# A change to a kernel

A Trainium2 kernel in Tile for eight cores. Each change is traced through the code before it is run; then its result is given, and at the end why.

## The inputs

From the reference program:

~~~python
D_MODEL = 1024
BATCH = 1
SEQ = 2048
DEPTH = 1
CHUNK = 64
CONV_CH = 512
CONV_HEADS = 8
CONV_WIDTH = 31
SSM_CH = 512
SSM_GROUP_CH = 16
SSM_GROUPS = SSM_CH // SSM_GROUP_CH
SSM_STATE = 64
D_MIX = CONV_CH + SSM_CH
D_IN = 2 * CONV_CH + SSM_CH
N_EXPERTS = 64
TOP_K = 8
N_ROUTE_GROUPS = 8
TOPK_ROUTE_GROUPS = 4
D_EXPERT = 256
ROUTED_SCALE = 2.5
MOE_BLOCK = 128
NORM_EPS = 1e-6
kernel_name = 'hymba_conformer_s5_moe_block'
_drawn_inputs = setup_float32
def setup_float32(seed: int = 0) -> dict:
    key = jax.random.key(0)
    ks = iter(jax.random.split(key, 40))
    f32 = jnp.float32
    def nrm(shape, scale):
        return jax.random.normal(next(ks), shape, f32) * scale
    def gain(shape):
        return 1.0 + nrm(shape, 0.05)
    L = DEPTH
    G, P, H = SSM_GROUPS, SSM_STATE, SSM_GROUP_CH
    inp = {}
    inp['x'] = nrm((BATCH, SEQ, D_MODEL), 1.0)
    inp['c'] = nrm((BATCH, D_MODEL), 1.0)
    inp['w_ada'] = nrm((L, D_MODEL, 6 * D_MODEL), D_MODEL ** -0.5)
    inp['b_ada'] = nrm((L, 6 * D_MODEL), 0.02)
    inp['g_pre_mix'] = gain((L, D_MODEL))
    inp['g_post_mix'] = gain((L, D_MODEL))
    inp['w_in'] = nrm((L, D_MODEL, D_IN), D_MODEL ** -0.5)
    inp['conv_w'] = nrm((L, CONV_WIDTH, 1, CONV_CH), CONV_WIDTH ** -0.5)
    inp['conv_b'] = nrm((L, CONV_CH), 0.02)
    inp['conv_ln_g'] = gain((L, CONV_CH))
    inp['conv_ln_b'] = nrm((L, CONV_CH), 0.02)
    inp['ssm_a_re'] = -0.5 + nrm((L, G, P), 0.01)
    inp['ssm_a_im'] = jnp.broadcast_to(jnp.pi * jnp.arange(P, dtype=f32), (L, G, P)) + nrm((L, G, P), 0.01)
    inp['ssm_log_dt'] = jax.random.uniform(next(ks), (L, G), f32, minval=math.log(0.001), maxval=math.log(0.1))
    inp['ssm_b_re'] = nrm((L, G, P, H), (2 * H) ** -0.5)
    inp['ssm_b_im'] = nrm((L, G, P, H), (2 * H) ** -0.5)
    inp['ssm_c_re'] = nrm((L, G, H, P), (2 * P) ** -0.5)
    inp['ssm_c_im'] = nrm((L, G, H, P), (2 * P) ** -0.5)
    inp['ssm_d'] = nrm((L, SSM_CH), 1.0)
    inp['ssm_w_glu'] = nrm((L, SSM_CH, SSM_CH), SSM_CH ** -0.5)
    inp['ssm_b_glu'] = nrm((L, SSM_CH), 0.02)
    inp['g_out_conv'] = gain((L, CONV_CH))
    inp['g_out_ssm'] = gain((L, SSM_CH))
    inp['w_out'] = nrm((L, D_MIX, D_MODEL), D_MIX ** -0.5)
    inp['g_pre_ffn'] = gain((L, D_MODEL))
    inp['g_post_ffn'] = gain((L, D_MODEL))
    inp['w_router'] = nrm((L, D_MODEL, N_EXPERTS), D_MODEL ** -0.5)
    inp['b_router'] = nrm((L, N_EXPERTS), 0.01)
    inp['we_gate'] = nrm((L, N_EXPERTS, D_MODEL, D_EXPERT), D_MODEL ** -0.5)
    inp['we_up'] = nrm((L, N_EXPERTS, D_MODEL, D_EXPERT), D_MODEL ** -0.5)
    inp['we_down'] = nrm((L, N_EXPERTS, D_EXPERT, D_MODEL), D_EXPERT ** -0.5)
    inp['ws_gate'] = nrm((L, D_MODEL, D_EXPERT), D_MODEL ** -0.5)
    inp['ws_up'] = nrm((L, D_MODEL, D_EXPERT), D_MODEL ** -0.5)
    inp['ws_down'] = nrm((L, D_EXPERT, D_MODEL), D_EXPERT ** -0.5)
    return inp
def setup_float32(seed=0):
    import zlib
    import numpy as np
    out = dict(_drawn_inputs(seed))
    spreads = {}
    factors = {'ssm_a_re': 5.791, 'ssm_b_glu': 2.85}
    for name, (base, spread) in spreads.items():
        noise = np.random.default_rng([zlib.crc32(name.encode()), seed]).standard_normal(out[name].shape)
        drawn = base * np.exp(spread * noise) if base else spread * noise
        out[name] = __import__('jax').numpy.asarray(drawn.astype(out[name].dtype))
    for name, factor in factors.items():
        out[name] = (out[name] * factor).astype(out[name].dtype)
    return out
def setup_inputs():
    return {k: jnp.asarray(v).astype(jnp.bfloat16) for k, v in setup_float32(0).items()}
~~~

## The kernel

This version passes the check below. Parts that the changes do not touch are left out, as marked.

~~~python
import math
import numpy as np
from concourse import bass, mybir
from concourse.libnrt import PhysicalAddress, get_dma_mask_from_physical, logical_to_physical_core_id
F32 = mybir.dt.float32
F16 = mybir.dt.float16
BF = mybir.dt.bfloat16
I32 = mybir.dt.int32
ACT = mybir.ActivationFunctionType
ALU = mybir.AluOpType
AX = mybir.AxisListType
ALL8 = [list(range(8))]
# ... lines 13 to 24 left out
        "ssm_c_im": (None, CORES, None, None),
        "ssm_d": (None, CORES),
    }
class Mem:
    def __init__(self, pool, cap):
        self.pool, self.cap, self.used, self.slots, self.ph, self.n = pool, cap, [], {}, (0, 0), 0
        self.top = 0
    def place(self, size, ph):
# ... lines 33 to 38 stand in the diff
        return off
    def fit(self, size, ph, off):
        for o, z, p in sorted(u for u in self.used if u[2][0] <= ph[1] and ph[0] <= u[2][1]):
            if o - off >= size:
                break
            off = max(off, o + z)
        return off
    def reserve(self, name, size, off, ph):
        self.slots[name] = ([off], size, [0])
        self.used.append((off, size, ph))
    def hold(self, name, size, ph, bufs=1):
        self.slots[name] = ([self.place(size, ph) for _ in range(bufs)], size, [0])
    def tile(self, shape, dt, name, ph=None, tag=None, bufs=1):
        size = int(np.prod(shape[1:])) * (4 if dt in (F32, I32) else 2)
        size = -(-size // 32) * 32
        ph = ph or self.ph
        key = tag or name
        if key not in self.slots:
            self.slots[key] = ([self.place(size, ph) for _ in range(bufs)], size, [0])
        offs, sz, cnt = self.slots[key]
        assert size <= sz, key
        off = offs[cnt[0] % len(offs)]
        cnt[0] += 1
        self.n += 1
        return self.pool.tile(shape, dt, name="%s_%d" % (name, self.n), offset=off)
class View:
    def __init__(self, mem):
        self.mem, self.ph = mem, (0, 2)
    def tile(self, shape, dt, name, ph=None, tag=None, bufs=1):
        return self.mem.tile(shape, dt, name, ph or self.ph, tag, bufs)
def make_consts(nc, pool):
# ... lines 70 to 84 left out
    c["last"] = nc.vector.tensor_copy(sel8[:], ident[0:8, 0:8].unsqueeze(2).to_broadcast([8, 8, 128]))
# ... lines 86 to 90 left out
    c.update(ones=ones, ident=ident, ident16=ident16, identb=identb, ones16=ones16, mean16=mean16)
    return c
def kernel(tc, ins, outs):
    nc = tc.nc
    pid = nc.partition_id()
    V, S, G, T = nc.vector, nc.scalar, nc.gpsimd, nc.tensor
    with tc.sbuf_pool(name="sb", bufs=1) as sb, \
            tc.psum_pool(name="ps", bufs=1) as ps, \
            tc.tile_pool(name="dr", bufs=1, space=bass.MemoryType.DRAM) as dr:
        keep = Mem(sb, 192 * 1024)
# ... lines 101 to 107 stand in the diff
            keep.hold(name, size, ph, bufs)
        C = make_consts(nc, keep)
        x2 = keep.tile([128, 2, 1024], F32, name="x2", ph=(2, 5))
        h2 = keep.tile([128, 2, 1024], F16, name="h2", ph=(2, 3.1))
        C["yacc"] = dr.tile([2176, 1024], BF, name="yacc")
        mixer(tc, nc, pid, ins, C, keep, ps, dr, x2, h2)
        moe(tc, nc, pid, ins, outs, C, keep, ps, dr, x2, h2)
def rsq(nc, out, ss, n, tmp, first=None):
    V = nc.vector
    t, u = tmp[:, 0], tmp[:, 1]
    (first or V).tensor_scalar(t, ss, 1.0 / n, EPS, op0=ALU.mult, op1=ALU.add)
    V.tensor_scalar(u.bitcast(I32), t.bitcast(I32), 1, None, op0=ALU.arith_shift_right)
    V.tensor_scalar(t, t, 0.5, None, op0=ALU.mult)
    V.tensor_scalar(out.bitcast(I32), u.bitcast(I32), -1.0, 1597463007.0, op0=ALU.mult, op1=ALU.add)
    for _ in range(2):
        V.tensor_tensor(u, out, out, op=ALU.mult)
        V.tensor_tensor(u, u, t, op=ALU.mult)
        V.scalar_tensor_tensor(out, u, 1.5, out, op0=ALU.subtract, op1=ALU.mult)
class After:
    def __init__(self, tc, eng, first):
        self.tc, self.eng, self.first = tc, eng, first
    def __getattr__(self, name):
        f = getattr(self.eng, name)
        def call(*args, **kw):
            r = f(*args, **kw)
            self.tc.add_manual_dep(r.ins, self.first.ins.name,
                                   mybir.DependencyInfo(mybir.DependencyClass.NoSync, mybir.DependencyReason.DATA), reason="order")
            return r
        return call
def mm(ps, name="mm"):
    return ps.tile([128, 512], F32, name=name, tag="mm", bufs=6)
def mm16(ps):
    return ps.tile([128, 1024], F16, name="mmh", tag="mm", bufs=6)
def load_perm(nc, t, src):
    for r in range(8):
        nc.sync.dma_start(t[16 * r:16 * r + 16, :], src[64 * r:64 * r + 64].rearrange("(g h) -> h g", h=16),
                            allow_slow_non_contiguous=True)
def mixer(tc, nc, pid, ins, C, keep, ps, dr, x2, h2):
    V, S, G, T = nc.vector, nc.scalar, nc.gpsimd, nc.tensor
    P = View(keep)
    P.ph = (0, 2)
    TWO_PI = 6.2831850
    MAGIC = 12582912.0
    id16, idb = C["ident16"], C["identb"]
# ... lines 152 to 189 left out
    for i, nm in enumerate(["conv_b", "conv_ln_g", "conv_ln_b", "g_out_conv"]):
        D(vec[4 * i:4 * i + 4, :], ins[nm][0, :].rearrange("(k p) -> k p", p=128))
    vmask = P.tile([128, 1], F32, name="vmask", ph=(0, 0.8))
    C["rank"] = keep.tile([128, 1], F32, name="rank", ph=(0, 4))
    D(C["rank"][:], C["rank_d"][bass.ds(pid, 1), :, :].rearrange("a p o -> (a p) o"))
    D(vmask[:], C["mask_d"][bass.ds(pid, 1), :, :].rearrange("a p o -> (a p) o"))
    identE = P.tile([128, 128, 32], BF, name="identE", ph=(0, 1))
    ie = G.tensor_copy(identE[:], idb[:].unsqueeze(2).to_broadcast([128, 128, 32]))
    GE = After(tc, G, ie)
    pA = P.tile([8, 128], BF, name="pA", ph=(0, 1))
    for hf in range(2):
# ... lines 201 to 204 left out
    ptb = ps.tile([128, 1024], BF, name="ptb", tag="trb", bufs=2)
    for j in range(4):
        tl_ = T.transpose(ptb[:, 32 + 32 * j:63 + 32 * j], cw[:, 128 * j:128 * j + 128], idb[0:31, 0:31])
# ... lines 208 to 224 left out
    pta, ptc = mm(ps), mm(ps)
# ... lines 226 to 231 left out
    mall = keep.tile([8, 768], F32, name="mall", ph=(0, 1))
# ... lines 233 to 235 left out
    junk = P.tile([128, 1024], F16, name="junk")
    ss = P.tile([128, 4], F32, name="ss", ph=(0, 0.8))
    V.memset(ss[:], 1.0)
    S.activation(junk[:], x[:, 0, :], ACT.Square, accum_out=ss[:, 0:1])
    junk2 = P.tile([128, 1024], F16, name="junk2", ph=(0, 0.3))
    j2 = After(tc, V, C["last"]).scalar_tensor_tensor(junk2[:], x[:, 1, :], 1.0, x[:, 1, :], op0=ALU.mult, op1=ALU.mult, accum_out=ss[:, 1:2])
    S.activation(junk[0:32, :], xh[:], ACT.Square, accum_out=ss[0:32, 2:3])
# ... lines 243 to 245 left out
    xn = P.tile([128, 2, 1024], F16, name="xn", ph=(0, 0.8))
    xhn = P.tile([32, 1024], F16, name="xhn", ph=(0, 0.8))
    V.tensor_scalar(xn[:, 0, :], x[:, 0, :], rs[:, 0:1], None, op0=ALU.mult)
    V.tensor_scalar(xn[:, 1, :], x[:, 1, :], rs[:, 1:2], None, op0=ALU.mult)
    V.tensor_scalar(xhn[:], xh[:], rs[0:32, 2:3], None, op0=ALU.mult)
    px = []
    for k in range(8):
        if k % 3 == 0:
            pq = mm16(ps)
        px.append(pq[:, 288 * (k % 3):288 * (k % 3) + 288])
        for i in range(2):
            T.transpose(px[k][:, 128 * i:128 * i + 128], xn[:, i, 128 * k:128 * k + 128], id16[:])
        xl_ = T.transpose(px[k][:, 256:288], xhn[:, 128 * k:128 * k + 128], id16[0:32, 0:32])
# ... lines 259 to 262 left out
    ptb = ps.tile([128, 1024], BF, name="ptb", tag="trb", bufs=2)
    TD.transpose(ptb[:, 0:8], pA[:], idb[0:8, 0:8])
    TD.transpose(ptb[:, 8:12], ldtw[:], idb[0:4, 0:4])
# ... lines 266 to 273 left out
    for k in range(8):
        dst = wss[:, k, :, :].rearrange("p j (s h) -> p s j h", s=8)
        src = wins[:, k, :].rearrange("p (s j h) -> p s j h", s=8, j=4)
        if k % 2:
            wl = G.tensor_copy(dst, src)
        elif k % 4:
            S.copy(dst, src)
        else:
            VD.tensor_copy(dst, src)
    ptb = ps.tile([128, 1024], BF, name="ptb", tag="trb", bufs=2)
    T.transpose(ptb[:, 0:8], g1[:], idb[0:8, 0:8])
    T.transpose(ptb[:, 8:24], vec[:], idb[0:16, 0:16])
    g1c = P.tile([128, 8], F32, name="g1c", ph=(0, 0.8))
    V.tensor_copy(g1c[:], ptb[:, 0:8])
    vecs = keep.tile([128, 16], F32, name="vecs", ph=(0, 2))
# ... lines 289 to 300 left out
    ph = P.tile([128, 2, 4, 18], F32, name="ph", ph=(0, 0.9))
# ... lines 302 to 306 left out
    S.activation(ph[:], ph[:], ACT.Sin, scale=TWO_PI)
    mcol = keep.tile([128, 48], F32, name="mcol", ph=(0, 1))
# ... lines 309 to 320 left out
    for k in range(8):
        src = px[k][:, 0:256].rearrange("p (i n) -> p i n", i=2)
# ... lines 323 to 394 left out
    wo = P.tile([128, 8, 1024], BF, name="wo", ph=(0.5, 2))
# ... lines 396 to 404 left out
    gains = {}
# ... lines 406 to 409 left out
        gains[gname] = gb
# ... lines 411 to 433 left out
    pidle = mm(ps)
    TI = After(tc, T, C["vin"])
    for _ in range(8):
        TI.matmul(pidle[:], idb[:], wing[:, 0, 0:512], start=True, stop=True)
    ST = After(tc, S, ta)
    ptb = ps.tile([128, 1024], BF, name="ptb", tag="trb", bufs=2)
    T.transpose(ptb[:, 0:64], cin1[:], idb[0:64, 0:64])
    T.transpose(ptb[:, 64:128], cin2[:], idb[0:64, 0:64])
# ... lines 442 to 462 left out
    for nm, off in (("sin", 0.0), ("cos", 0.25)):
        t = P.tile([128, 4, 256], F32, name="tab_" + nm, ph=(0, 1))
        tr = P.tile([128, 4, 256], F32, name="tabr", ph=(0.5, 0.6))
        eng = chain if nm == "cos" else After(tc, G, wl)
        for g in range(4):
            eng.tensor_scalar(t[:, g, :], ic[:], f8[:, g:g + 1], off, op0=ALU.mult, op1=ALU.add)
        eng.tensor_scalar(tr[:], t[:], MAGIC, MAGIC, op0=ALU.add, op1=ALU.subtract)
        tl = eng.tensor_tensor(t[:], t[:], tr[:], op=ALU.subtract)
        sl = ST.activation(t[:], t[:], ACT.Sin, scale=TWO_PI)
        if nm == "cos":
# ... lines 473 to 475 left out
        trig[nm] = t
# ... lines 477 to 479 left out
    V.tensor_copy(Q[:, 112:128], id16[0:16, 0:16])
    Q8 = P.tile([16, 8, 16], BF, name="Q8", ph=(0, 1))
    V.tensor_copy(Q8[:], idb[0:16, 0:16].unsqueeze(1).to_broadcast([16, 8, 16]))
    dgs.append(diag(1, After(tc, G, r2l)))
    zv = zall[:].rearrange("h r g (c t) -> h t g r c", t=8)
    U = P.tile([128, 4, 256], F16, name="U", ph=(0.5, 1))
    for gp in range(2):
        pu = mm(ps)
# ... lines 488 to 490 left out
        ul = ST.copy(U[:, 2 * gp:2 * gp + 2, :].rearrange("p a b -> p (a b)"), pu[:])
    TU = After(tc, T, tu)
    pd = mm(ps)
# ... lines 494 to 498 left out
    pw = ps.tile([128, 1024], F16, name="ptr", tag="trb", bufs=2)
    for g in range(4):
        TU.transpose(pw[:, 128 * g:128 * g + 128], Vp[:, g, 0:8, :].rearrange("p a b -> p (a b)"), id16[:])
        TU.transpose(pw[:, 512 + 128 * g:640 + 128 * g], V2[:, g].rearrange("p a b -> p (a b)"), id16[:])
    S.copy(W1[:].rearrange("p a b -> p (a b)"), pw[:, 0:512])
    V.tensor_copy(W2[:].rearrange("p a b -> p (a b)"), pw[:, 512:1024])
    Tp = P.tile([128, 4, 128], F16, name="Tp", ph=(0.5, 1))
    ptp = mm(ps)
# ... lines 507 to 511 left out
    for g in range(4):
        V.scalar_tensor_tensor(Tp[:, g, :], C["ident"][:], dvec[:, g:g + 1], ptp[:, 128 * g:128 * g + 128], op0=ALU.mult, op1=ALU.add)
# ... lines 514 to 517 left out
    for gp in range(2):
        gs = slice(2 * gp, 2 * gp + 2)
        p1, p2 = mm(ps), mm(ps)
        for g in (2 * gp, 2 * gp + 1):
            o = 256 * (g % 2)
            T.matmul(p1[:, o:o + 256], W1[:, g, :], U[:, g, :], start=True, stop=True)
            pl2 = T.matmul(p2[:, o:o + 256], W2[:, g, :], U[:, g, :], start=True, stop=True)
# ... lines 525 to 536 left out
    C["wdn"] = wdn
# ... lines 538 to 545 left out
    def conv(j, dg, T, units=()):
# ... lines 547 to 555 left out
        pt = mm(ps)
# ... lines 557 to 560 left out
        if VTAPS[j]:
            C["yc"] = V.scalar_tensor_tensor(yc[:, j, :], pt[:, 0:256], vecs[:, j:j + 1], acc[:], op0=ALU.add, op1=ALU.add)
# ... lines 563 to 568 left out
    mhl = P.tile([8, 768], F16, name="mhl", ph=(1, 2))
    SR.copy(mhl[:], mall[:])
    gT = P.tile([64, 8, 256], F16, name="gT", ph=(1, 1))
    for k in range(2):
        py = mm(ps)
        ks = slice(128 * k, 128 * k + 128)
        for g in range(4):
            o = py[:, 128 * g:128 * g + 128]
            T.matmul(o, U[:, g, ks], Tp[:, g, :], start=True, stop=False)
# ... lines 578 to 581 left out
        pg = ps.tile([128, 1024], F16, name="ptr", tag="trb", bufs=2)
        for t in range(8):
            T.transpose(pg[0:64, 128 * t:128 * t + 128], Y[:, t].rearrange("c g h -> c (g h)"), id16[:])
        for hf in range(2):
            (S.copy if hf else V.tensor_copy)(gT[:, 4 * k + 2 * hf:4 * k + 2 * hf + 2, :].rearrange("p s (c t) -> p t s c", t=8),
                                              pg[0:64, :].rearrange("p (t s c) -> p t s c", t=8, s=4)[:, :, 2 * hf:2 * hf + 2, :])
    rows, units = {}, []
    def unit(t, gb, base, add1, hf):
        pt = mm(ps)
        o = base + 512 * hf
        done = 0
        while done < 512:
            r, f = divmod(o + done, 768)
            n = min(512 - done, 768 - f)
            T.matmul(pt[:, done:done + n], C["sel8"][:, r, :], mhl[:, f:f + n], start=True, stop=True)
            done += n
        sl = slice(512 * hf, 512 * hf + 512)
        if gb is not None:
            rt = P.tile([128, 512], F16, name="rt", ph=(1, 1), bufs=4)
            SR.activation(rt[:], pt[:], ACT.Copy, bias=add1)
            (After(tc, G, wl1) if base == 5120 else G).tensor_tensor(t[:, sl], rt[:], gb[:, sl], op=ALU.mult)
        else:
            SR.copy(t[:, sl], pt[:])
    for nm, base, gname, add1 in [("Gm", 2048, "g_post_mix", 0.0), ("A2", 4096, "g_pre_ffn", 1.0), ("B2", 3072, None, 0.0),
                                  ("Gf", 5120, "g_post_ffn", 0.0)]:
        rows[nm] = keep.tile([128, 1024], F16, name=nm, ph=(1, 5 if nm == "Gf" else 2))
        for hf in range(2):
            units.append((rows[nm], gains.get(gname), base, add1, hf))
    C.update(rows)
# ... lines 611 to 620 left out
    for j in (1, 2):
        if j > 1:
            dgs.append(diag(j, VX))
        conv(j, dgs[j][0], After(tc, T, rl2), units)
    dgs.append(diag(3, VX))
    b = P.tile([128, 4, 256], F16, name="b", ph=(1, 2))
    bgh = P.tile([128, 4], F32, name="bgh", ph=(1, 2))
    V.tensor_scalar(bgh[:], bg[:], 0.5, None, op0=ALU.mult)
# ... lines 629 to 635 stand in the diff
        pt = mm(ps)
        for g in range(4):
            T.matmul(pt[:, 0:256], wgp[:, g, j, :], gB[:, g, :], start=g == 0, stop=g == 3)
        sg = P.tile([128, 256], F32, name="sg", ph=(1, 1), tag="sg", bufs=4)
        th = S.activation(sg[:], pt[:, 0:256], ACT.Tanh, scale=0.5, bias=bgh[:, j:j + 1])
        V.scalar_tensor_tensor(b[:, j, :], sg[:], 1.0, gB[:, j, :], op0=ALU.add, op1=ALU.mult)
    epsc = P.tile([128, 1], F32, name="epsc2", ph=(1, 2))
    V.memset(epsc[:], EPS)
    warm = P.tile([128, 1], F32, name="warm0", ph=(1, 1))
    S1 = After(tc, S, th)
    S1.activation(warm[:], epsc[:], ACT.Sqrt)
    conv(3, dgs[3][0], After(tc, T, rl2), units)
    bs = P.tile([128, 4, 256], F16, name="bs", ph=(1, 2))
    VD = After(tc, V, C["yc"])
# ... lines 650 to 653 left out
    def sums(t):
        pss = ps.tile([128, 8], F32, name="pss", tag="mm", bufs=6)
        for i in range(2):
            for j in range(4):
                T.matmul(pss[:, i:i + 1], split(t, j, i), C["ones16"][:, 0:1], start=j == 0, stop=j == 3)
        return pss
    def part(t, i, hf, w0, TT):
        po = mm(ps)
        for j in range(4):
            TT.matmul(po[:], split(t, j, i), wo[:, w0 + j, 512 * hf:512 * hf + 512], start=j == 0, stop=j == 3)
        return po
    pm = mm(ps)
    for j in range(4):
        T.matmul(pm[:, 0:256], C["mean16"][:], yc[:, j, :], start=j == 0, stop=j == 3)
# ... lines 668 to 670 left out
    sq = P.tile([128, 4, 256], F16, name="sq", ph=(1, 1))
    for j in range(4):
        S.activation(sq[:, j, :], dd[:, j, :], ACT.Square)
    pss = sums(bsq)
    S1.activation(tq[:, 0, 2:4], pss[:, 0:2], ACT.Sqrt, scale=1.0 / 2048, bias=epsc[:])
    V.reciprocal(rab[:, 2:4], tq[:, 0, 2:4])
    def side(i, hf):
        po = part(bs, i, hf, 4, T)
# ... lines 679 to 684 stand in the diff
    sd = P.tile([128, 256], F32, name="sd", ph=(1, 1))
    rt_ = S1.activation(sd[:], pvv[:, 0:256], ACT.Sqrt, bias=epsc[:])
    S2 = After(tc, S, rt_)
    warm = P.tile([128, 1], F32, name="warm3", ph=(1, 1))
    S2.activation(warm[:], epsc[:], ACT.Silu)
    V.reciprocal(sd[:], sd[:])
    a = P.tile([128, 4, 256], F16, name="a", ph=(1, 2))
    asq = P.tile([128, 4, 256], F16, name="asq", ph=(1, 1))
    for j in range(4):
        dm = V.tensor_tensor(dd[:, j, :], dd[:, j, :], sd[:], op=ALU.mult)
        sl_ = S2.activation(a[:, j, :], dd[:, j, :], ACT.Silu, bias=vecs[:, 8 + j:9 + j], scale=vecs[:, 4 + j:5 + j])
    warm = P.tile([128, 1], F32, name="warm1", ph=(2, 2))
    SQ = After(tc, S, sl_)
    SQ.activation(warm[:], epsc[:], ACT.Sqrt)
# ... lines 699 to 706 left out
    SQ.activation(tq[:, 0, 0:2], pss[:, 0:2], ACT.Sqrt, scale=1.0 / 512, bias=epsc[:])
    V.reciprocal(rab[:, 0:2], tq[:, 0, 0:2])
    def fetch_gate_up(js, mark):
        G.tensor_copy(wgu[0:1, js[0]:js[-1] + 1, 0, 0:1], mark)
        G.tensor_copy(wgu[0:1, js[0]:js[-1] + 1, 0, 256:257], mark)
        for j in js:
            for q, nm in enumerate(("we_gate", "we_up")):
                nc.sync.dma_start(wgu[:, j, :, 256 * q:256 * q + 256], ins[nm][0, bass.ds(pid + 8 * j, 1), :, :].rearrange("a (k p) n -> p (a k) n", p=128))
    C["fetch"] = fetch_gate_up
    wgu = P.tile([128, 8, 8, 512], BF, name="wgu", ph=(2, 4))
    C["wgu"] = wgu
    mark = gB[0:1, 3, 254:255]
    wsg = P.tile([128, 8, 512], BF, name="wsg", ph=(2, 3.1))
    wr = P.tile([128, 8, 64], BF, name="wr", ph=(2, 3.1))
    br = P.tile([128, 64], BF, name="br", ph=(2, 3.1))
    for t in (wr, wsg):
        G.tensor_copy(t[0:1, 0, 0:1], mark)
    G.tensor_copy(br[0:1, 0:1], mark)
    G.tensor_copy(wsg[0:1, 0, 256:257], mark)
    nc.sync.dma_start(wr[:], ins["w_router"][0].rearrange("(k p) n -> p k n", p=128))
    nc.sync.dma_start(br[:], ins["b_router"][0, :].partition_broadcast(128))
    nc.sync.dma_start(wsg[:, :, 0:256], ins["ws_gate"][0].rearrange("(k p) n -> p k n", p=128))
    nc.sync.dma_start(wsg[:, :, 256:512], ins["ws_up"][0].rearrange("(k p) n -> p k n", p=128))
# ... lines 730 to 765 stand in the diff
SPILL = 5
EARLY = 4
PIECES = {4: (0, 1), **{b: (b - 3,) for b in range(5, 19)}}
def moe_consts(nc, C, P, G):
    V = nc.vector
    iv = P.tile([128, 16], I32, name="iv", ph=(3, 3.9))
    tokT = P.tile([128, 16], F16, name="tokT", ph=(3, 3.9))
    G.iota(iv[:].rearrange("p (r i) -> p r i", i=2), pattern=[[256, 8], [1, 2]], base=1, channel_multiplier=2)
    G.tensor_copy(tokT[:], iv[:])
    io128 = P.tile([128, 128], F16, name="io128", ph=(3, 3.9))
    G.iota(io128[:], pattern=[[1, 128]], base=0, channel_multiplier=0, allow_small_or_imprecise_dtypes=True)
    ltab = P.tile([128, 128, 2], F16, name="ltab", ph=(3, 3.9))
    G.tensor_scalar(ltab[:], io128[:].unsqueeze(2).to_broadcast([128, 128, 2]), 1.0, None, op0=ALU.add)
    btab = P.tile([128, 16, 128], F16, name="btab", ph=(3, 3.9))
    G.tensor_copy(btab[:], io128[:, 0:16].unsqueeze(2).to_broadcast([128, 16, 128]))
    tri = P.tile([128, 128], F16, name="tri", ph=(3, 3.9))
    G.affine_select(out=tri[:], in_=C["ones16"][:], pattern=[[1, 128]], compare_op=ALU.is_gt, fill=0.0, base=0, channel_multiplier=-1)
    G.tensor_scalar(tri[:], tri[:], 1.0, None, op0=ALU.subtract)
    d0 = P.tile([128, 8, 16], F32, name="d0", ph=(3, 3.9))
    V.memset(d0[:], 1.0)
    V.memset(d0[:, :, 0:1], 0.0)
    one8 = P.tile([128, 8], F32, name="one8", ph=(3, 4))
    V.memset(one8[:], 1.0)
    jm = P.tile([128, 8], F32, name="jm", ph=(3, 3.9))
    G.memset(jm[:], 1.0)
    G.affine_select(out=jm[:], in_=jm[:], pattern=[[-16, 8]], compare_op=ALU.is_ge, fill=0.0, base=0, channel_multiplier=1)
    G.affine_select(out=jm[:], in_=jm[:], pattern=[[16, 8]], compare_op=ALU.is_ge, fill=0.0, base=15, channel_multiplier=-1)
    pidx = P.tile([128, 1], I32, name="pidx", ph=(3, 3.9))
    G.iota(pidx[:], pattern=[[0, 1]], base=0, channel_multiplier=1)
    io72 = P.tile([128, NB], F32, name="io72", ph=(3, 3.9))
    G.iota(io72[:], pattern=[[1, NB]], base=0, channel_multiplier=0, allow_small_or_imprecise_dtypes=True)
    lidx = P.tile([128, 1], F32, name="lidx", ph=(3, 4))
    G.iota(lidx[:], pattern=[[0, 1]], base=2048, channel_multiplier=1, allow_small_or_imprecise_dtypes=True)
    lane0 = P.tile([128, 1], F32, name="lane0", ph=(3, 4))
    G.iota(lane0[:], pattern=[[0, 1]], base=0, channel_multiplier=1, allow_small_or_imprecise_dtypes=True)
    return tokT, io128, ltab, btab, tri, d0, one8, jm, pidx, io72, lidx, lane0
def moe(tc, nc, pid, ins, outs, C, keep, ps, dr, x2, h2):
    V, S, G, T = nc.vector, nc.scalar, nc.gpsimd, nc.tensor
    P = View(keep)
    P.ph = (3, 4)
    id16, idf, idb = C["ident16"], C["ident"], C["identb"]
    yacc, wgu, wdn = C["yacc"], C["wgu"], C["wdn"]
    wsg, wr, br = C["wsg"], C["wr"], C["br"]
    hall = dr.tile([2048, 1024], F16, name="hall")
# ... lines 810 to 832 stand in the diff
    for f in range(2):
        pgs, pus = mm(ps), mm(ps)
        for k in range(8):
            T.matmul(pgs[:, 0:256], wsg[:, k, 128 * f:128 * f + 128], h2T[:, k, :], start=k == 0, stop=k == 7)
        for k in range(8):
            T.matmul(pus[:, 0:256], wsg[:, k, 256 + 128 * f:384 + 128 * f], h2T[:, k, :], start=k == 0, stop=k == 7)
        sils = P.tile([128, 256], F32, name="sils%d" % f, ph=(3, 3.2))
        SK.activation(sils[:], pgs[:, 0:256], ACT.Silu)
        shared.append((sils, pus))
    bia = P.tile([128, 2, 64], F32, name="bia", ph=(3, 3.1))
    V.tensor_tensor(bia[:], score[:], br[:].unsqueeze(1).to_broadcast([128, 2, 64]), op=ALU.add)
# ... lines 844 to 863 left out
    for i in range(2):
        V.scalar_tensor_tensor(rep[:, i, :], score[:, i, :], 1.0, rep[:, i, :], op0=ALU.mult, op1=ALU.mult, accum_out=ssum[:, i:i + 1])
    V.tensor_scalar(ssum[:, 0:2], ssum[:, 0:2], 1e-20, None, op0=ALU.add)
    V.reciprocal(ssum[:, 2:4], ssum[:, 0:2])
    gate = P.tile([128, 2, 8, 8], F16, name="gate", ph=(3, 3.1))
    gT64 = P.tile([64, 2, 128], F16, name="gT64", ph=(3, 3.1))
    pg = ps.tile([128, 1024], F16, name="ptr", tag="trb", bufs=2)
    for i in range(2):
        gl_ = V.tensor_scalar(gate[:, i].rearrange("p q j -> p j q"), rep[:, i, :].rearrange("p (j q) -> p j q", j=8), ssum[:, 2 + i:3 + i], 2.5,
                        op0=ALU.mult, op1=ALU.mult)
# ... lines 874 to 879 stand in the diff
    hcol.__exit__(None, None, None)
    for f, (sils, pus) in enumerate(shared):
        After(tc, V, gl_).tensor_tensor(mTs[:, f, :], sils[:], pus[:, 0:256], op=ALU.mult)
    C["fetch"](range(4, 8), gall[0:1, 0, 0, 0:4].unsqueeze(2))
    VG = After(tc, V, gl_)
    VG.tensor_scalar(pidx[:], pidx[:], 15, None, op0=ALU.bitwise_and)
    bidx = P.tile([128, 1], F32, name="bidx", ph=(3, 3.9))
    VG.tensor_copy(bidx[:], pidx[:])
    pt = ps.tile([128, 1024], F16, name="ptr", tag="trb", bufs=2)
    for t in range(16):
        T.transpose(pt[:, 8 * t:8 * t + 8], gall[:, t // 2, t % 2, :], id16[0:8, 0:8])
# ... lines 891 to 894 left out
    pp = mm(ps)
    Mf = M[:].rearrange("p j t -> p (j t)")
    T.matmul(pp[:, 128:256], C["ones16"][:], Mf, start=True, stop=True)
    T.matmul(pp[:, 0:128], tri[:], Mf, start=True, stop=True)
    fj = lambda t: t[:].rearrange("p j t -> p (j t)")
    inc = P.tile([128, 8, 16], F32, name="inc", ph=(3, 3.9))
    V.tensor_tensor_scan(fj(inc), fj(d0), pp[:, 128:256], 0.0, op0=ALU.mult, op1=ALU.add)
# ... lines 902 to 915 left out
    G.tensor_copy(tokB[:], tokT[:].unsqueeze(1).to_broadcast([128, 8, 16]))
    b2 = V.tensor_tensor(B[:, 2], fj(bfl).unsqueeze(1).to_broadcast(sh), btab[:], op=ALU.is_equal)
# ... lines 918 to 920 left out
    ptab = mm(ps)
    sh4 = [128, 8, 128, 2]
    lane = lambda j: lf[:, j, :].rearrange("p (a c) -> p a c", c=2).unsqueeze(2).to_broadcast(sh4)
    lanes = ltab[:].unsqueeze(1).to_broadcast(sh4)
    As = {j: P.tile(sh4, F16, name="Ag%d" % j, ph=(3.2, 3.9)) for j in (6, 7)}
    G.tensor_tensor(As[7][:], lane(7), lanes, op=ALU.subtract)
    for t in range(16):
        S.activation(As[6][:, t // 2, :, t % 2], io128[:], ACT.Square, bias=nlf[:, t:t + 1])
    rl_ = S.activation(As[6][:], As[6][:], ACT.Relu, scale=-1.0, bias=1.0)
    After(tc, S, rl_).activation(As[7][:], As[7][:], ACT.Square)
    S.activation(As[7][:], As[7][:], ACT.Relu, scale=-1.0, bias=1.0)
# ... lines 932 to 948 left out
    V.tensor_tensor_scan(binc[:], one8[:], nb[:], 0.0, op0=ALU.mult, op1=ALU.add)
    bq = P.tile([128, 4], F32, name="bq", ph=(3, 3.9))
    jt = P.tile([128, 8], F32, name="jt", ph=(3, 3.9))
    V.scalar_tensor_tensor(jt[:], jm[:], 1.0, nb[:], op0=ALU.mult, op1=ALU.mult, accum_out=bq[:, 1:2])
    V.scalar_tensor_tensor(jt[:], jm[:], 1.0, binc[:], op0=ALU.mult, op1=ALU.mult, accum_out=bq[:, 2:3])
# ... lines 954 to 959 left out
    V.tensor_scalar(Sel[:], io72[:], bq[:, 2:3], None, op0=ALU.is_equal)
    tT = P.tile([128, 2, 128], F16, name="tT", ph=(3.2, 4))
    pt3 = ps.tile([128, 1024], F16, name="ptr", tag="trb", bufs=2)
    for v in range(2):
        T.transpose(pt3[:, 128 * v:128 * v + 128], tab[:, v].rearrange("p j b -> p (j b)"), id16[:])
    V.tensor_copy(tT[:].rearrange("p a b -> p (a b)"), pt3[:, 0:256])
    pf = mm(ps)
    for v in range(2):
        T.matmul(pf[:, OWN * v:OWN * v + OWN], tT[:, v, :], Sel[:, 0:OWN], start=True, stop=True)
    def slots(tok, gate, n, nm):
        ig = P.tile([128, n], I32, name="idg" + nm)
        V.tensor_scalar(ig[:], tok, 1.0, 0.0, op0=ALU.subtract, op1=ALU.max)
        gf = P.tile([128, n], F32, name="fl" + nm)
        S.copy(gf[:], gate)
        sf = P.tile([128, 2, n], F32, name="sf" + nm)
        si = P.tile([128, 2, n], I32, name="si" + nm)
        V.tensor_scalar(sf[:, 0, :], tok, 0.5, lidx[:, 0:1], op0=ALU.is_lt, op1=ALU.mult)
# ... lines 977 to 979 left out
        isc = P.tile([128, n], I32, name="ids" + nm)
        V.tensor_tensor(isc[:], sf[:, 0, :], sf[:, 1, :], op=ALU.add)
        return ig, gf, isc
    idg, fl, ids = slots(pf[:, 0:OWN], pf[:, OWN:2 * OWN], OWN, "_own")
    je = P.tile([1, OWN], F32, name="je", ph=(3.2, 3.9))
    V.memset(je[:], 0.0)
    for j in range(7):
        V.scalar_tensor_tensor(je[:], io72[0:1, 0:OWN], binc[0:1, j:j + 1], je[:], op0=ALU.is_ge, op1=ALU.add)
# ... lines 988 to 993 left out
    V.scalar_tensor_tensor(jt7[:, 0:7], binc[:, 0:7], lane0[:, 0:1], one8[:, 0:7], op0=ALU.is_le, op1=ALU.mult, accum_out=jr[:])
    V.scalar_tensor_tensor(brow[:, 256:257], jr[0:NB], 8.0, C["rank"][0:NB], op0=ALU.mult, op1=ALU.add)
# ... lines 996 to 999 left out
    P.ph = (4, 4.6)
# ... lines 1001 to 1004 left out
    def flip(xg):
        pq = ps.tile([128, 1024], F16, name="ptr", tag="trb", bufs=2)
        for k in range(8):
            T.transpose(pq[:, 128 * k:128 * k + 128], xg[:, 128 * k:128 * k + 128], id16[:])
        xT = P.tile([128, 1024], F16, name="xT", bufs=3)
        S.copy(xT[:, 0:512], pq[:, 0:512])
        V.tensor_copy(xT[:, 512:1024], pq[:, 512:1024])
# ... lines 1012 to 1015 left out
    def gate_up(xT, w, gate_ap):
        pgu = mm(ps)
# ... lines 1018 to 1024 left out
    def turn(m):
        pm = ps.tile([128, 1024], F16, name="ptr", tag="trb", bufs=2)
        for f in range(2):
            T.transpose(pm[:, 128 * f:128 * f + 128], m[:, 128 * f:128 * f + 128], id16[:])
# ... lines 1029 to 1032 left out
    def down(mT, w, ids_ap):
        ye = P.tile([128, 1024], BF, name="ye", bufs=3)
        for hf in range(2):
            po = mm(ps)
            for f in range(2):
                T.matmul(po[:], mT[:, 128 * f:128 * f + 128], w[1](f, hf), start=f == 0, stop=f == 1)
            ev = (S.copy, V.tensor_copy)[hf](ye[:, 512 * hf:512 * hf + 512], po[:])
            lastS.append(ev)
# ... lines 1041 to 1043 left out
    def share():
        pr = mm(ps)
        T.matmul(pr[0:NB, 0:256], Sel[:], tT[:].rearrange("p a b -> p (a b)"), start=True, stop=True)
        S.copy(brow[:, 0:256], pr[0:NB, 0:256])
# ... lines 1048 to 1052 left out
    def pick():
# ... lines 1054 to 1056 left out
        V.tensor_tensor_scan(cum[:], one8[0:32], sur[:], 0.0, op0=ALU.mult, op1=ALU.add)
# ... lines 1058 to 1060 left out
        V.scalar_tensor_tensor(g, lane0[0:32], 8.0, C["rank"][0:32], op0=ALU.mult, op1=ALU.add)
        V.scalar_tensor_tensor(t8[:], cum[:], g, one8[0:32], op0=ALU.is_le, op1=ALU.mult, accum_out=r)
        V.scalar_tensor_tensor(t8[:], cum[:], g, sur[:], op0=ALU.is_le, op1=ALU.mult, accum_out=lo)
        V.tensor_tensor(ok, g, cum[:, 7:8], op=ALU.is_lt)
        V.scalar_tensor_tensor(row, r, float(NB), g, op0=ALU.mult, op1=ALU.add)
        V.scalar_tensor_tensor(row, row, float(OWN - (NB - 1)), lo, op0=ALU.add, op1=ALU.subtract)
        V.tensor_tensor(row, row, ok, op=ALU.mult)
# ... lines 1068 to 1075 left out
    def spread(xr):
        pq = ps.tile([128, 1024], F16, name="ptr", tag="trb", bufs=2)
        T.transpose(pq[:, 0:32], xr[:, 0:128], id16[0:32, 0:32])
        T.transpose(pq[:, 32:64], xr[:, 128:256], id16[0:32, 0:32])
        T.transpose(pq[0:1, 64:96], xr[:, 256:257], id16[0:32, 0:32])
        eF = P.tile([1, 32], I32, name="eF")
        V.tensor_copy(eF[:], pq[0:1, 64:96])
        return slots(pq[:, 0:32], pq[:, 32:64], 32, "_all") + (eF,)
    def borrow(e, late=False, n=None):
        ph, nm = ((4.5, 4.6), "_late") if late else ((4, 4.6), "")
        wgs = P.tile([128, 8, 512], BF, name="wgs" + nm, ph=ph, bufs=SPILL - EARLY if late else EARLY)
        wds = [P.tile([128, 1, 1024], BF, name="wds" + nm, ph=ph, bufs=2 * (SPILL - EARLY if late else EARLY)) for _ in range(2)]
        src = lambda nm: ins[nm][0, bass.ds(e, 1), :, :].rearrange("a (k p) n -> p (a k) n", p=128)
        pieces = [[(wgs[:, :, 0:256], src("we_gate"))], [(wgs[:, :, 256:512], src("we_up"))], [(wds[f][:], src("we_down")[:, f:f + 1]) for f in range(2)]]
# ... lines 1090 to 1101 left out
    pidle = mm(ps)
    for _ in range(8):
        T.matmul(pidle[:], idb[:], wdn[:, 0, 0, 0:512], start=True, stop=True)
# ... lines 1105 to 1107 left out
    for b in range(BLOCKS):
        if b + 4 < BLOCKS:
            xg.append(gather(cols(b + 4)[0]))
# ... lines 1111 to 1114 left out
        if b + 2 < BLOCKS:
            xT.append(flip(xg[b + 2]))
        mT = turn(ml[b])
        if b + 1 < BLOCKS:
            ml.append(gate_up(xT[b + 1], weights(b + 1), cols(b + 1)[1]))
# ... lines 1120 to 1123 left out
        for n in PIECES.get(b, ()):
# ... lines 1125 to 1133 left out
            for dst, src in piece:
                GP.tensor_copy(dst[0:1, 0, 0:1], ml[b][0:1, 0:1])
                nc.sync.dma_start(dst, src)
    pidle = mm(ps)
    for _ in range(18):
        T.matmul(pidle[:], idb[:], wsd[:, 0, 0:512], start=True, stop=True)
    idF, flF, isF, eF = tabs["all"]
    (_, (kmax,)) = nc.values_load_multi_w_load_instructions(kmi[0:1, 0:1], min_val=0, max_val=32)
    with tc.For_i(SPILL, kmax) as b:
# ... lines 1143 to 1149 left out
        for dst, src in sum(todo, []):
            nc.sync.dma_start(dst, src)
        down(turn(gate_up(flip(gather(cidg[:])), w, cg[:, 0:1])), w, cids[:])
    P.ph = (5, 5)
# ... lines 1154 to 1156 left out
    st = P.tile([128, 4], F32, name="st5")
    rr = P.tile([128, 4], F32, name="rr5")
    epsc = P.tile([128, 1], F32, name="epsc")
    V.memset(epsc[:], EPS)
    warm = P.tile([128, 1], F32, name="warm5")
    After(tc, S, lastS[-2]).activation(warm[:], epsc[:], ACT.Sqrt)
    ov = outs[0][0].rearrange("(r p i) (h d) -> p i h r d", p=128, i=2, h=2)
    pys = [mm(ps) for _ in range(4)]
    for i in range(2):
        for hf in range(2):
            for f in range(2):
                T.matmul(pys[2 * i + hf][:], mTs[:, f, 128 * i:128 * i + 128], wsd[:, f, 512 * hf:512 * hf + 512], start=f == 0, stop=False)
    with tc.collective(replica_groups=ALL8, shared_outs=[ys[:], fin[:]], sems=8) as col:
# ... lines 1170 to 1174 left out
        for i in range(2):
# ... lines 1176 to 1178 left out
            for hf in range(2):
                col.wait_inc(col.sems[2 * i + hf], 16, acquire=[ys[:, i, hf]])
                for r in range(8):
                    T.matmul(py[hf][:], idb[:], ys[:, i, hf, r, :], start=False, stop=r == 7)
                S5.activation(jk[:], py[hf][:], ACT.Square, accum_out=st[:, 2 * i + hf:2 * i + hf + 1])
            for hf in range(2):
                if hf:
                    sm = V.tensor_tensor(rr[:, i:i + 1], st[:, 2 * i:2 * i + 1], st[:, 2 * i + 1:2 * i + 2], op=ALU.add)
                sl = slice(512 * hf, 512 * hf + 512)
                (After(tc, V, sm) if hf else V5).tensor_tensor(yt[:, sl], py[hf][:], C["Gf"][:, sl], op=ALU.mult)
            root = S.activation(rr[:, i:i + 1], rr[:, i:i + 1], ACT.Sqrt, scale=1.0 / 1024, bias=epsc[:])
            V.reciprocal(rr[:, 2 + i:3 + i], rr[:, i:i + 1])
            for hf in range(2):
                sl = slice(512 * hf, 512 * hf + 512)
                last = V.scalar_tensor_tensor(xo[:, i, sl], yt[:, sl], rr[:, 2 + i:3 + i], x2[:, i, sl], op0=ALU.mult, op1=ALU.add)
            V5, S5 = After(tc, V, last), After(tc, S, root)
            for arm in tc.SwitchCoreId([mybir.EngineType.Pool], n=128):
                me = arm.logical % 8
                phys = [logical_to_physical_core_id(arm.logical - me + r, arm.node_id_4) for r in range(8)]
                dst = PhysicalAddress.from_phys(phys[0])
                for hf in range(2):
                    col.remote_dma(fin[:, i, hf, me, :], xo[:, i, 512 * hf:512 * hf + 512], remote_sem=col.sems[4 + 2 * i + hf], pid=dst.pnc,
                                   routing_id=dst.rid, dma_engine_mask=get_dma_mask_from_physical(arm.pa.phys, dst.phys))
                if me == 0:
                    for q in (2 * i, 2 * i + 1):
                        col.wait_inc(col.sems[4 + q], sum(bin(get_dma_mask_from_physical(c, dst.phys)).count("1") for c in phys),
                                     acquire=[fin[:, q // 2, q % 2]])
                        G.dma_start(ov[:, q // 2, q % 2], fin[:, q // 2, q % 2])
~~~

## The check

Each version is built for the chip and then run in the instruction-level simulator with its race detector on. The run must end, and the outputs must be finite and agree with the reference within bounds. A version can fail by a data race, a semaphore race, a deadlock, NaN or inf, wrong values, a read of memory that it has not written, or a refusal by the build. The simulator fills memory that was never written with NaN and refuses most reads of bytes that still belong to an earlier tile. Tile gives a tile its slot at its first write; tiles of one tag take their slots in the order in which the code first writes them, while other ready work may be reordered; a deadlock over slots is found when the kernel is built.

## Change 1, to the kernel above

~~~diff
--- before.py
+++ after.py
@@ -33,6 +33,8 @@
         late = 94 * 1024
         lows = (0, late, 158 * 1024) if ph[1] < 0.5 else (158 * 1024, 142 * 1024, 126 * 1024, late, 0) if ph[1] < 1 else (late, 0) if ph[1] < 2 or ph[0] > 4 else (0,)
         off = next((s for s in (self.fit(size, ph, low) for low in lows) if s + size <= self.cap), None)
+        if off is None:
+            for o,z,p in sorted(u for u in self.used if u[2][0] <= ph[1] and ph[0] <= u[2][1]): print("U",o,z,p,[k for k,v in self.slots.items() if o in v[0] and v[1]==z])
         assert off is not None, ("sbuf full", size, ph)
         self.used.append((off, size, ph))
         self.top = max(self.top, off + size)
@@ -101,7 +103,7 @@
         keep.ph = (0, 9)
         keep.reserve("wgu", 65536, 94 * 1024, (2, 4))
         keep.reserve("wdn", 32768, 158 * 1024, (1, 4))
-        for name, size, ph, bufs in [("wo", 16384, (0.5, 2), 1), ("oo", 8192, (1, 2), 1), ("x2", 8192, (2, 5), 1), ("h2", 4096, (2, 3.1), 1),
+        for name, size, ph, bufs in [("wo", 16384, (0.5, 2), 1), ("oo", 8192, (1, 3.1), 1), ("x2", 8192, (2, 5), 1), ("h2", 4096, (2, 3.1), 1),
                                      ("wg", 4096, (0.5, 1), 1), ("wgp", 4096, (1, 1), 1), ("mhl", 1536, (1, 2), 1), ("Gf", 2048, (1, 5), 1),
                                      ("Gm", 2048, (1, 2), 1), ("A2", 2048, (1, 2), 1), ("B2", 2048, (1, 2), 1), ("gb", 2048, (0.5, 2), 3),
                                      ("gB", 2048, (1, 2), 1), ("a", 2048, (1, 2), 1), ("x", 4096, (0, 2), 1), ("junk", 2048, (0, 2), 1)]:
@@ -629,7 +631,7 @@
     gsf = P.tile([128, 4], F32, name="gsf", ph=(1, 2))
     V.tensor_scalar(gsf[:], gs_[:], 0.5, None, op0=ALU.mult)
     bsq = P.tile([128, 4, 256], F16, name="bsq", ph=(1, 1))
-    oo = P.tile([128, 2, 1024], F32, name="oo", ph=(2, 2))
+    oo = P.tile([128, 2, 1024], F32, name="oo", ph=(1, 3.1))
     tq = P.tile([128, 2, 4], F32, name="tq", ph=(1, 2))
     rab = P.tile([128, 4], F32, name="rab", ph=(1, 2))
     for j in range(4):
@@ -679,6 +681,18 @@
         sl = slice(512 * hf, 512 * hf + 512)
         S1.activation(oo[:, i, sl], po[:], ACT.Copy, scale=rab[:, 2 + i:3 + i])
     side(0, 0)
+    pmd = ps.tile([128, 24], F32, name="pmd", tag="mm", bufs=6)
+    for q, m0 in ((0, 32), (1, 24)):
+        for k in range(8):
+            r, f = divmod(m0 + k, 6)
+            T.matmul(pmd[:, 8 * q + k:8 * q + k + 1], mhl[:, 128 * f:128 * f + 128], id16[0:8, r:r + 1], start=True, stop=True)
+    for k in range(8):
+        T.matmul(pmd[:, 16 + k:17 + k], gains["g_pre_ffn"][0:1, 128 * k:128 * k + 128], idb[0:1, 0:1], start=True, stop=True)
+    modT = keep.tile([128, 2, 8], F32, name="modT", ph=(1, 3.1))
+    gpT = P.tile([128, 8], F32, name="gpT", ph=(1, 2))
+    S1.copy(gpT[:], pmd[:, 16:24])
+    S1.copy(modT[:, 1, :], pmd[:, 8:16])
+    V.scalar_tensor_tensor(modT[:, 0, :], pmd[:, 0:8], 1.0, gpT[:], op0=ALU.add, op1=ALU.mult)
     pvv = mm(ps)
     for j in range(4):
         T.matmul(pvv[:, 0:256], C["mean16"][:], sq[:, j, :], start=j == 0, stop=j == 3)
@@ -730,36 +744,46 @@
     C.update(wsg=wsg, wr=wr, br=br)
     fetch_gate_up(range(4), gB[0:1, 3, 252:256].unsqueeze(2))
     st = P.tile([128, 8], F32, name="st", ph=(2, 2))
-    ro = P.tile([128, 8], F32, name="ro", ph=(2, 2))
-    def norm(c):
-        V.tensor_tensor(st[:, c:c + 1], st[:, c:c + 1], st[:, c + 1:c + 2], op=ALU.add)
-        r = SQ.activation(st[:, c + 1:c + 2], st[:, c:c + 1], ACT.Sqrt, scale=1.0 / 1024, bias=epsc[:])
-        V.reciprocal(ro[:, c:c + 1], st[:, c + 1:c + 2])
-        return ro[:, c:c + 1], r
+    ro = P.tile([128, 4], F32, name="ro", ph=(2, 2))
+    ogm = P.tile([128, 2, 1024], F32, name="ogm", ph=(2, 2))
+    xn = oo[:].bitcast(F16)
     halves = [(hf, slice(512 * hf, 512 * hf + 512)) for hf in range(2)]
-    rn = []
+    seq = [None]
+    def VS(name, *args, **kw):
+        r = getattr(After(tc, V, seq[0]) if seq[0] is not None else V, name)(*args, **kw)
+        seq[0] = r
+        return r
+    def ssq(t, c):
+        SQ.activation(junk[:], t, ACT.Square, accum_out=st[:, c:c + 1])
+        return SQ.activation(st[:, 4 + c:5 + c], st[:, c:c + 1], ACT.Sqrt, scale=1.0 / 1024, bias=epsc[:])
     for i in range(2):
         pas = [part(a, i, hf, 0, T) for hf in range(2)]
         for hf, sl in halves:
-            V.scalar_tensor_tensor(oo[:, i, sl], pas[hf][:], rab[:, i:i + 1], oo[:, i, sl], op0=ALU.mult, op1=ALU.add)
-            SQ.activation(junk[:, sl], oo[:, i, sl], ACT.Square, accum_out=st[:, 4 * i + hf:4 * i + hf + 1])
-            (V if i and hf else G).tensor_tensor(oo[:, i, sl], oo[:, i, sl], rows["Gm"][:, sl], op=ALU.mult)
-        rn.append(norm(4 * i)[0])
-    rn2 = []
+            VS("scalar_tensor_tensor", oo[:, i, sl], pas[hf][:], rab[:, i:i + 1], oo[:, i, sl], op0=ALU.mult, op1=ALU.add)
+        ssq(oo[:, i, :], i)
+        for hf, sl in halves:
+            og = ogm[:, i, sl]
+            if hf and not i:
+                VS("tensor_tensor", og, oo[:, i, sl], rows["Gm"][:, sl], op=ALU.mult)
+            else:
+                C["pool"] = G.tensor_tensor(og, oo[:, i, sl], rows["Gm"][:, sl], op=ALU.mult)
     for i in range(2):
+        VS("reciprocal", ro[:, i:i + 1], st[:, 4 + i:5 + i])
         for hf, sl in halves:
-            V.scalar_tensor_tensor(x2[:, i, sl], oo[:, i, sl], rn[i], x[:, i, sl], op0=ALU.mult, op1=ALU.add)
-            SQ.activation(junk[:, sl], x2[:, i, sl], ACT.Square, accum_out=st[:, 4 * i + 2 + hf:4 * i + 3 + hf])
-            r = (V if hf else G).tensor_tensor(oo[:, i, sl], x2[:, i, sl], rows["A2"][:, sl], op=ALU.mult)
-            if not hf:
-                C["pool"] = r
-        r, last = norm(4 * i + 2)
-        rn2.append(r)
+            VS("scalar_tensor_tensor", x2[:, i, sl], ogm[:, i, sl], ro[:, i:i + 1], x[:, i, sl], op0=ALU.mult, op1=ALU.add)
+        last = ssq(x2[:, i, :], 2 + i)
     for i in range(2):
+        VS("reciprocal", ro[:, 2 + i:3 + i], st[:, 6 + i:7 + i])
         for hf, sl in halves:
-            V.scalar_tensor_tensor(h2[:, i, sl], oo[:, i, sl], rn2[i], rows["B2"][:, sl], op0=ALU.mult, op1=ALU.add)
+            VS("tensor_scalar", xn[:, i, sl], x2[:, i, sl], ro[:, 2 + i:3 + i], None, op0=ALU.mult)
+        if i == 0:
+            for fn, t in (("mult", "A2"), ("add", "B2")):
+                src = xn if t == "A2" else h2
+                G.tensor_tensor(h2[:, 0, 0:512], src[:, 0, 0:512], rows[t][:, 0:512], op=getattr(ALU, fn))
+                VS("tensor_tensor", h2[:, 0, 512:1024], src[:, 0, 512:1024], rows[t][:, 512:1024], op=getattr(ALU, fn))
     warm = P.tile([128, 1], F32, name="warm2", ph=(2, 2))
     After(tc, S, last).activation(warm[:], epsc[:], ACT.Sigmoid)
+    C.update(xn=xn, modT=modT)
 VTAPS = (0, 0, 6, 14)
 NB = 80
 OWN = 16
@@ -810,23 +834,38 @@
     gall = P.tile([8, 8, 2, 128], F16, name="gall", ph=(2, 3.9))
     hcol = tc.collective(replica_groups=ALL8, shared_outs=[hall[:], gall[:]], sems=3)
     col = hcol.__enter__()
-    for i in range(2):
+    def send(i):
         col.remote_dma_broadcast_einops(hall[:].rearrange("(r i) d -> r i d", i=2)[:, i, :], h2[:, i, :],
                                          remote_sem=col.sems[i], repeat="R p f -> S (R p) f")
-    tokT, io128, ltab, btab, tri, d0, one8, jm, pidx, io72, lidx, lane0 = moe_consts(nc, C, P, After(tc, G, C["pool"]))
+    send(0)
+    xn, modT = C["xn"], C["modT"]
     h2T = P.tile([128, 8, 256], F16, name="h2T", ph=(3, 3.1))
-    for k in range(8):
-        pq = ps.tile([128, 1024], F16, name="ptr", tag="trb", bufs=2)
-        for i in range(2):
-            T.transpose(pq[:, 128 * i:128 * i + 128], h2[:, i, 128 * k:128 * k + 128], id16[:])
-        (S.copy if k % 2 else V.tensor_copy)(h2T[:, k, :], pq[:, 0:256])
-    pl = mm(ps)
+    pqs = [ps.tile([128, 1024], F16, name="ptr", tag="trb", bufs=2) for _ in range(2)]
     for i in range(2):
         for k in range(8):
-            T.matmul(pl[:, 64 * i:64 * i + 64], h2T[:, k, 128 * i:128 * i + 128], wr[:, k, :], start=k == 0, stop=k == 7)
+            o = 256 * (k % 4) + 128 * i
+            T.transpose(pqs[k // 4][:, o:o + 128], xn[:, i, 128 * k:128 * k + 128], id16[:])
+    for k in range(8):
+        o = 256 * (k % 4)
+        if k % 2:
+            S.activation(h2T[:, k, :], pqs[k // 4][:, o:o + 256], ACT.Identity, scale=modT[:, 0, k:k + 1], bias=modT[:, 1, k:k + 1])
+        else:
+            ev = V.tensor_scalar(h2T[:, k, :], pqs[k // 4][:, o:o + 256], modT[:, 0, k:k + 1], modT[:, 1, k:k + 1], op0=ALU.mult, op1=ALU.add)
+    VE = After(tc, V, ev)
+    for fn, t in (("mult", "A2"), ("add", "B2")):
+        src = xn if t == "A2" else h2
+        tk = G.tensor_tensor(h2[:, 1, 0:512], src[:, 1, 0:512], C[t][:, 0:512], op=getattr(ALU, fn))
+        VE.tensor_tensor(h2[:, 1, 512:1024], src[:, 1, 512:1024], C[t][:, 512:1024], op=getattr(ALU, fn))
+    C["pool"] = tk
+    tokT, io128, ltab, btab, tri, d0, one8, jm, pidx, io72, lidx, lane0 = moe_consts(nc, C, P, After(tc, G, tk))
+    pls = [ps.tile([128, 64], F32, name="pl", tag="mm", bufs=6) for _ in range(2)]
+    for k in range(8):
+        for i in range(2):
+            T.matmul(pls[i][:], h2T[:, k, 128 * i:128 * i + 128], wr[:, k, :], start=k == 0, stop=k == 7)
     R3 = lambda t: t[:].rearrange("p i (g e) -> p (i g) e", g=8)
     score = P.tile([128, 2, 64], F32, name="score", ph=(3, 3.1))
-    sg = S.activation(score[:].rearrange("p i e -> p (i e)"), pl[:, 0:128], ACT.Sigmoid)
+    for i in range(2):
+        sg = S.activation(score[:, i, :], pls[i][:], ACT.Sigmoid)
     SK = After(tc, S, sg)
     mTs = P.tile([128, 2, 256], F16, name="mTs", ph=(3, 5))
     shared = []
@@ -874,6 +913,7 @@
         T.transpose(pg[0:64, 128 * i:128 * i + 128], gate[:, i].rearrange("p q j -> p (q j)"), id16[:])
     S.copy(gT64[:].rearrange("p i t -> p (i t)"), pg[0:64, 0:256])
     col.remote_dma_broadcast_einops(gall[:], gT64[:], remote_sem=col.sems[2], rearrange="R (S j) i t -> S j R i t")
+    send(1)
     col.wait_inc(col.sems[2], 16, acquire=[gall[:]])
     for i in range(2):
         col.wait_inc(col.sems[i], 16, acquire=[hall[:].rearrange("(r i) d -> r i d", i=2)[:, i, :]])
~~~

### Trace

1. Hunks in order.
 - `Mem.place`: a print when no offset is found; the assert after it stays.
 - Holds: "oo" (8192 bytes) goes from phases (1, 2) to (1, 3.1); its tile call follows.
 - After `side(0, 0)`: PSUM tile `pmd` (tag "mm"), 24 one-column matmuls, SBUF tiles `modT` and `gpT`.
 - Mixer tail: `ogm` (8192 bytes, phase 2), `xn` as a bitcast of `oo`, Vector ops chained by `VS`, new `st` columns. h2 row 0 is finished here.
 - `moe`: `send(0)`; transposes of `xn` into two "trb" tiles; `h2T` by affine evacuation; h2 row 1 built from A2/B2; two "mm" tiles `pls`.
 - `send(1)` moves behind the gall broadcast.

2. Holds, placed by hand. Phases ending at 2 or 3.1 use `lows = (0,)`. `wo` 0–16384, `oo` 16384–24576, `x2` –32768, `h2` –36864. wg and wgp take the late region at 96256. `mhl` 36864–38400, `Gf` –40448, `Gm` –42496, `A2` –44544, `B2` –46592, three `gb` –52736, `gB` –54784, `a` –56832, `x` –60928, `junk` –62976. Widening oo moves none of these.

3. Does `ogm` fit? Its phase (2, 2) excludes everything below 62976, and wgu begins at 96256, leaving 33280 bytes. Visible claimants: wsg 8192, wr 1024, br 128, ogm 8192, gall 4096, b 2048, bs 2048, together 25728; about fifteen tiles of 32 to 64 bytes bring this near 26.5 KB. Constants of `make_consts` include ident (512), several 256-byte tiles and sel8 (probably 2048), about 4 KB. That is near 30.5 KB, with 2048 more bytes above wdn (194560 to 196608). Lines that could hold further phase-2 tiles, such as `yc` and `dd`, are left out. The total cannot be formed; the margin is small, and this stays a risk.

4. The modulation columns. q=0: m0=32, k=0..7, `divmod(32, 6)` = (5, 2), last `divmod(39, 6)` = (6, 3). mhl is [8, 768] and 768 = 6·128, so flat offset 32·128 = 4096 is A2's base. q=1: 24·128 = 3072 is B2's base, rows 4 to 5. Each matmul gives `mhl[r, 128f+m]` on partition m. The gain columns use K=1 with `idb[0:1, 0:1]`; gb has 2-byte elements by its 2048-byte slot. Columns 0–7, 8–15 and 16–23 are all written before they are read.

5. Do the repeated start flags in pmd's one bank lose data? The Trainium skill's PSUM page says a first matmul clears bits over the bank, not data. No column accumulates twice, so it closes. The Vector op has one PSUM input (`pmd`) and one SBUF input (`gpT`), which is legal. `modT[:, 0]` = (scale + 1)·gain, as A2 is made with add1 1.0.

6. pmd's slot: six "mm" buffers. pmd is released by two `S1.copy` calls and one Vector op. They need only mhl, the gains and `th`, all earlier, and nothing they need waits on a later mm tile. No slot cycle.

7. The tail, i=0: two VS writes of `oo`, `ssq` into st column 0 and square root into 4, then ogm half 0 on Pool and half 1 on Vector. i=1: st 1 and 5, both halves on Pool. Reciprocals read `st[:, 4+i]`, giving ro 0 and 1. x2 = ogm·ro + x, which equals the old order of gain and rstd. Then `ssq(x2[:, i, :], 2+i)` writes 2+i and 6+i, and the second reciprocals read 6+i. All columns match.

8. Can the VS chain cycle? Vector order: oo(0), ogm(0, half 1), oo(1), then reciprocal and x2 for each i, then reciprocal and xn for i=0, h2 row 0 mult and add, reciprocal and xn for i=1. Each needs only Scalar, Pool or PE work whose inputs come earlier in that list. The h2 row 0 half on Pool needs xn[0], also earlier. No loop.

9. `xn = oo[:].bitcast(F16)`: rows become 2048 F16 elements, and `xn[:, i, 0:1024]` covers the first 2048 bytes of oo's row i. Does it overwrite a live oo? xn[0] needs x2[0], which needs ogm[0], but the squares over oo[0] and `oo` readers on Pool and Scalar are separate accesses; it is one tile, and Tile tracks write-after-read on it. Only written halves are read later: `xn[:, i, 128k:128k+128]` ends at 1024. The hold to 3.1 keeps the bytes through the moe reads.

10. A2 and B2 are held only for phases (1, 2), yet `moe` reads `C[t][:, 0:512]` after h2T is written. Does h2T land on them? h2T has phase (3, 3.1) and 4096 bytes; fit starts at 0, and the lowest overlapping user is oo at 16384. 16384 − 0 ≥ 4096, so h2T sits at 0–4096, over `wo`, whose last reader is `part`. gall starts at phase 2 and so avoids A2/B2. All moe_consts tiles come after these reads in the code and their Pool ops are behind `tk`; d0 and one8 are Vector memsets of later tiles that wait for release. The old-tile read closes at `fit`.

11. Transposes: o = 256·(k%4) + 128·i, first 0, middle (k=2, i=1) 640, last 896, ending at 1024: one 2 KiB bank per tile, two "trb" buffers, both freed by evacuation before `pg`. Evacuation alternates Scalar and Vector on one bank; Tile orders same-bank pairs. `modT[:, 0, k:k+1]` and `modT[:, 1, k:k+1]` are both F32, so the rule of the Trainium skill's VectorE page on two pointer scalars of one dtype holds. The result is xn·(1+scale)·g + shift, the transposed h2.

12. Router: with k outer and i inner, two groups are open at once. In one bank the second start would clear the first's bits; `pls` gives each its own tile, hence its own bank. Slots: two pls and four of pgs/pus make six, and pls is freed by the sigmoids. Closes.

13. `send(1)`: sems[1] still gets its one broadcast per core and its wait of 16 still follows. Every core issues gall, then send(1), then waits on sems[2], 0 and 1. send(1) needs h2 row 1, which depends on no data that this collective brings (hall, gall), so no cross-core cycle. h2 is held to 3.1, and tiles starting at 3.2 come after `hcol.__exit__`.

14. oo's 8192 bytes in phases 3 to 3.1 push early moe tiles elsewhere, but 4096–16384 and 40448–62976 are free at phase 3. It is a modest shift.

15. No race, hang or wrong value follows from the printed lines. The riskiest new access is the read of A2/B2 in `moe`, closed by h2T's placement at offset 0. The open risk is space for `ogm`; a bitcast that changes the element size is a smaller one. Forecast: a pass, with a build refusal the next likeliest.

Verdict before the run: it passes the check (chance of passing: 73 in 100).

### Result

The version passed the check.

## Why change 1 passed

A near version deadlocked:

~~~text
concourse.bass_interp.DeadlockException: Deadlock detected!
Tile xn_175_1309 (needed by I-1353, InstTensorScalarPtr from kernel.py::134) is waiting for a slot of tag 'offset=190944 bytes=4096 bufs=1 align_bytes=32' of pool 'sb' (bufs=1); live tiles on the bytes of that tag's free slots: wdn_122_849.
If tiles on the same bytes must be live at the same time, give one of them other bytes, for example with offset= or a larger ring window.
Core 0, ins I-1354, InstTensorScalarPtr from kernel.py::134 deadlocked waiting for instruction I-1353, InstTensorScalarPtr from kernel.py::134 to start in instruction I-1354
[cut]
~~~

From that version to this one (the hunks that bear on the fault; 4 others are left out):

~~~diff
--- before.py
+++ after.py
@@ -104,5 +104,5 @@
         keep.reserve("wgu", 65536, 94 * 1024, (2, 4))
         keep.reserve("wdn", 32768, 158 * 1024, (1, 4))
-        for name, size, ph, bufs in [("wo", 16384, (0.5, 2), 1), ("oo", 8192, (1, 2), 1), ("x2", 8192, (2, 5), 1), ("h2", 4096, (2, 3.1), 1),
+        for name, size, ph, bufs in [("wo", 16384, (0.5, 2), 1), ("oo", 8192, (1, 3.1), 1), ("x2", 8192, (2, 5), 1), ("h2", 4096, (2, 3.1), 1),
                                      ("wg", 4096, (0.5, 1), 1), ("wgp", 4096, (1, 1), 1), ("mhl", 1536, (1, 2), 1), ("Gf", 2048, (1, 5), 1),
                                      ("Gm", 2048, (1, 2), 1), ("A2", 2048, (1, 2), 1), ("B2", 2048, (1, 2), 1), ("gb", 2048, (0.5, 2), 3),
@@ -747,5 +747,5 @@
     ro = P.tile([128, 4], F32, name="ro", ph=(2, 2))
     ogm = P.tile([128, 2, 1024], F32, name="ogm", ph=(2, 2))
-    xn = keep.tile([128, 2, 1024], F16, name="xn", ph=(2, 3.1))
+    xn = oo[:].bitcast(F16)
     halves = [(hf, slice(512 * hf, 512 * hf + 512)) for hf in range(2)]
     seq = [None]
~~~

The point most likely to break is where the late `xn` lives. `Mem.tile` finds a slot by `key = tag or name`, and `ph` counts only `if key not in self.slots`. The mixer had already made `xn = P.tile([128, 2, 1024], F16, name="xn", ph=(0, 0.8))` through `View`, in the same `Mem`.

The near version's `keep.tile(..., name="xn", ph=(2, 3.1))` therefore got the old offset, and its phases were ignored. The message gives offset=190944 and bytes=4096, that is 190944 to 195040. `wdn` is reserved at 158 * 1024 = 161792 for 32768 bytes, up to 194560, in phases (1, 4). The message names `wdn_122_849` as the live tile, so I-1353, the first named instruction needing `xn`, waited for ever.

The passing line `xn = oo[:].bitcast(F16)` allocates nothing. It uses `oo`, held at 16384 to 24576, and the hold `("oo", 8192, (1, 3.1), 1)` keeps every tile whose phases meet 1 to 3.1 off those bytes, which the transposes and then the row 1 multiplies of `h2` in `moe` still read. The rule comes from the code (`Mem.tile`) and the message.

The A2 and B2 reads in `moe` outlast their phase (1, 2). `h2T` falls at 0 to 4096 and the `moe_consts` tiles need 6208 bytes, so they fit below 16384, clear of A2 and B2 at 42496 to 46592.

On a chip. No chip run of this version is shown, and a pass in the simulator leaves that open.

The trace in hindsight. The forecast was right. Step 9 decided it: `xn` lies in `oo`, and "The hold to 3.1 keeps the bytes through the moe reads". It never asked whether a new tile name already owns a slot, which is what the near version broke on.

Step 13 is false in "then waits on sems[2], 0 and 1": `col.wait_inc` by default only declares the counts and executes nothing; later accesses to `gall` and `hall` wait. Its conclusion stands.

Step 3's doubt about room for `ogm` and the bitcast doubt of step 15 are settled by the pass. Step 3 rested partly on left-out lines and an estimated constants total. Other recounted figures hold: 33280, 25728, and the offsets 0, 640 and 896.

To carry over. When a change adds a tile to an allocator that keys slots by name, check whether that name already has a slot, because here the earlier offset is reused and the new phases are ignored. When it aliases an old tile instead, check that tile's held phases reach the last read.
